# A change to a kernel

A Trainium2 kernel in raw Bass. Each change is traced through the code before it is run; then its result is given, and at the end why.

## The inputs

From the reference program:

~~~python
D_MODEL = 1024
BATCH = 1
SEQ = 256
DEPTH = 2
HEAD_DIM = 64
ROT_DIM = HEAD_DIM // 4
ROPE_THETA = 500000.0
NORM_EPS = 1e-6
MIX_WIDTH = D_MODEL
S5_WIDTH = MIX_WIDTH // 2
S5_GROUP = 16
S5_GROUPS = S5_WIDTH // S5_GROUP
S5_STATE = 64
MOBA_WIDTH = MIX_WIDTH - S5_WIDTH
MOBA_HEADS = MOBA_WIDTH // HEAD_DIM
MOBA_BLOCK = 256
MOBA_TOPK = 3
MOBA_QCHUNK = 32
EVEN_SPLITS = (S5_WIDTH, MOBA_WIDTH, MOBA_WIDTH, MOBA_WIDTH)
EVEN_PROJ = sum(EVEN_SPLITS)
RWKV_WIDTH = MIX_WIDTH // 2
RWKV_HEADS = RWKV_WIDTH // HEAD_DIM
RWKV_W_LORA = 64
RWKV_A_LORA = 64
RWKV_G_LORA = 128
RWKV_GN_EPS = 64e-5
RWKV_SPLITS = (RWKV_WIDTH, RWKV_WIDTH, RWKV_WIDTH, RWKV_W_LORA, RWKV_A_LORA, RWKV_G_LORA)
RWKV_PROJ = sum(RWKV_SPLITS)
DSA_WIDTH = MIX_WIDTH - RWKV_WIDTH
DSA_HEADS = DSA_WIDTH // HEAD_DIM
DSA_IDX_HEADS = 4
DSA_IDX_DIM = HEAD_DIM
DSA_TOPK = 256
DSA_QBLOCK = 128
DSA_SPLITS = (DSA_WIDTH, HEAD_DIM, HEAD_DIM, DSA_IDX_HEADS * DSA_IDX_DIM, DSA_IDX_DIM, DSA_IDX_HEADS)
~~~

The reference program's inputs, by name, type and shape:

~~~text
x: float32 [1, 256, 1024]
e_norm_mix: float32 [1, 1024]
e_w_in: float32 [1, 1024, 2048]
s5_a_re: float32 [1, 32, 64]
s5_a_im: float32 [1, 32, 64]
s5_log_dt: float32 [1, 32]
s5_b_re: float32 [1, 32, 64, 16]
s5_b_im: float32 [1, 32, 64, 16]
s5_c_re: float32 [1, 32, 16, 64]
s5_c_im: float32 [1, 32, 16, 64]
s5_d: float32 [1, 512]
s5_glu_w: float32 [1, 512, 512]
s5_glu_b: float32 [1, 512]
e_w_out: float32 [1, 1024, 1024]
e_norm_ffn: float32 [1, 1024]
ffn_w_gate: float32 [1, 1024, 2816]
ffn_w_up: float32 [1, 1024, 2816]
ffn_w_down: float32 [1, 2816, 1024]
o_norm_mix: float32 [1, 1024]
o_w_in: float32 [1, 1024, 2756]
rwkv_mu: float32 [1, 1792]
rwkv_w0: float32 [1, 512]
rwkv_w_up: float32 [1, 64, 512]
rwkv_a0: float32 [1, 512]
rwkv_a_up: float32 [1, 64, 512]
rwkv_g_up: float32 [1, 128, 512]
rwkv_k_k: float32 [1, 512]
rwkv_k_a: float32 [1, 512]
rwkv_r_k: float32 [1, 8, 64]
rwkv_ln_w: float32 [1, 512]
rwkv_ln_b: float32 [1, 512]
o_w_out: float32 [1, 1024, 1024]
o_norm_ffn: float32 [1, 1024]
moe_router: float32 [1, 1024, 8]
moe_w_gate: float32 [1, 8, 1024, 3584]
moe_w_up: float32 [1, 8, 1024, 3584]
moe_w_down: float32 [1, 8, 3584, 1024]
final_norm: float32 [1024]
~~~

## The kernel

This version passes the check below. Parts that the changes do not touch are left out, as marked.

~~~python
import math
from contextlib import ExitStack
import numpy as np
import concourse.bass as bass
from concourse import mybir
D, T, P = 1024, 256, 128
KD, NT = D // P, T // P
HD, HEADS = 64, 8
MW = HEADS * HD
KM = MW // P
G5, C5, N5 = 32, 16, 64
R5, LC = G5 // 2, 4
N4 = T // LC
FFN, FFE, NE = 2816, 3584, 8
FB = 512
# ... lines 16 to 19 left out
CAP = 96
# ... lines 21 to 26 left out
PAIR_SLOTS = 3
# ... lines 28 to 41 left out
def constants():
# ... lines 43 to 47 left out
    out["ones"] = np.ones((P, P), f)
# ... lines 49 to 52 left out
    out["time"] = np.broadcast_to(np.arange(T, dtype=f), (P, T)).copy()
# ... lines 54 to 71 left out
    out["earlier"] = (r < c).astype(f)
# ... lines 73 to 75 left out
    cos, sin = np.ones((P, T), f), np.zeros((P, T), f)
# ... lines 77 to 116 left out
def trunk(nc, a, consts_dram, out):
    f32, i32 = mybir.dt.float32, mybir.dt.int32
    ALU, ACT, AX = mybir.AluOpType, mybir.ActivationFunctionType, mybir.AxisListType.X
    ADD, SUB, MUL = ALU.add, ALU.subtract, ALU.mult
    v, act_, pe_ = nc.vector, nc.scalar, nc.tensor
# ... lines 122 to 125 left out
    def sem(name):
        if name not in sems:
            sems[name] = ctx.enter_context(nc.semaphore(name))
        return sems[name]
    STEPS = {"s5_prep": ["s5_raw", "pcol_first", "s5_angle", "s5p_ready", "s5_turns", "s5_powers", "s5_b", "u_scaled", "s5_gt",
                         "frac_ready", "h_ready", "s5_states", "out_hi0", "out_hi1", "glu_raw"],
             "s5_turned": ["s5_raw_T", "c_T", "K_done"],
             "s5_pool": ["s5_zero"],
# ... lines 134 to 140 stand in the diff
        return sem(of), STEPS[of].index(name) + 1
    f32r = mybir.dt.float32r
    spans = [("ring", PAIR_SLOTS * KD * FB), ("ring2", (SLOTS - PAIR_SLOTS) * KD * FB), ("arena", ARENA), ("yT", KD * T)]
    with ExitStack() as views:
        ring_r, ring2_r, arena_r, yT_r = (views.enter_context(nc.sbuf_tensor(n + "_r", [P, w], f32r)) for n, w in spans)
    ring, ring2, arena, yT_flat = (sb(n, w) for n, w in spans)
    coff, ncon = const_layout()
    NHEAD, NFIRST = coff["time"][0], coff["perm"][0]
    con = sb("con", ncon)
    hT = sb("hT", KD * T)[:, :].rearrange("p (k t) -> p k t", k=KD)
    xnT = sb("xnT", KD * T)[:, :].rearrange("p (k t) -> p k t", k=KD)
    yT = yT_flat[:, :].rearrange("p (k t) -> p k t", k=KD)
    pcol = sb("pcol", NVEC)
    bank = [ctx.enter_context(nc.psum_tensor(f"bank{i}", [P, 512], f32)) for i in range(8)]
    def C(name):
        o, n = coff[name]
        return con[:, o:o + n]
# ... lines 158 to 168 left out
    L0, end = carve(arena, 0, [("uT", KM * T), ("qT", KM * T), ("kT", KM * T), ("V", NT * MW),
                               ("um", 4 * T), ("pT", 512), ("Hre", R5 * 5 * C5), ("Him", R5 * 5 * C5), ("G", R5 * P),
                               ("X", R5 * N4), ("w2", R5 * N4), ("pow", 2 * R5 * 5), ("prm", 8 * R5)])
    assert end <= ARENA, end
    free_slots = (5 - PAIR_SLOTS) * KD * FB
    pre, end = carve(ring2, free_slots, [("xtok", NT * D), ("small", 16 * P), ("vecs", P), ("tl", P), ("B", 512),
                                        ("Cn", 512), ("Bz", 2 * R5 * 32), ("GT", R5 * N4)])
    assert end <= (SLOTS - PAIR_SLOTS) * KD * FB
# ... lines 177 to 265 left out
    def flat(ap):
        return ap.rearrange("p a b -> p (a b)")
# ... lines 268 to 272 left out
    L1, end = carve(arena, 0, L1_LAYOUT)
# ... lines 274 to 276 left out
    sc, end = carve(ring, 0, [("lw", KM * T), ("L", KM * T), ("Em", KM * T), ("KK", KM * T), ("A", KM * T),
# ... lines 278 to 280 left out
    sc6, end = carve(ring2, (6 - PAIR_SLOTS) * KD * FB, [("Z", MW), ("U", MW), ("S", MW // 2), ("Slam", MW // 2), ("ya", MW),
# ... lines 282 to 306 left out
    MOE_LAYOUT = [("xtok", NT * D), ("htok", NT * D), ("xhi", NT * D), ("ht", 2 * FM), ("onehot", 2 * NT * CAP),
# ... lines 308 to 313 left out
    MO, end = carve(arena, 0, MOE_LAYOUT)
# ... lines 315 to 321 left out
    hsq = MO["xhi"].rearrange("p (k t) -> p k t", k=KD)
# ... lines 323 to 325 left out
    mtok = MO["xtok"].rearrange("p (t d) -> p t d", t=NT)
    htok = MO["htok"].rearrange("p (t d) -> p t d", t=NT)
    onehot = MO["onehot"][:, 0:NT * CAP].rearrange("p (t s) -> p t s", t=NT)
# ... lines 329 to 345 left out
    router = MO["router"].rearrange("p (k e) -> p k e", k=KD)
    lg, e1, e2, t16, sel, gate, rank = (MO[n].rearrange("p (t e) -> p t e", t=NT) for n in (
# ... lines 348 to 381 left out
    def _(sp):
# ... lines 383 to 452 left out
        sp.wait_ge(*step("work_ready"))
# ... lines 454 to 462 left out
    def _(pool):
        pl = nc.gpsimd
        chain = [0]
        def link(ins):
            chain[0] += 1
            ins.then_inc(sem("pool_chain"), 1)
            pool.wait_ge(sem("pool_chain"), chain[0])
# ... lines 470 to 473 left out
        for t in range(NT):
            for dst, src in ((Kh, shf[:, 4:8, :]), (Bh, Ag)):
                for ci in range(2):
                    c = 2 * t + ci
                    cs_ = slice(CHUNK * c, CHUNK * c + CHUNK)
                    pl.tensor_tensor(dst[:, :, cs_], src[:, :, cs_],
                                     lam[:, :, c:c + 1].to_broadcast([P, KM, CHUNK]), MUL).then_inc(
# ... lines 481 to 484 left out
            pl.tensor_tensor(mk, mk, pair_mask[:, None, :].to_broadcast([P, HEADS, P]), MUL).then_inc(
# ... lines 486 to 514 left out
    def _(act):
# ... lines 516 to 525 left out
        def link(ins):
            chain[0] += 1
            ins.then_inc(sem("act_chain"), 1)
            act.wait_ge(sem("act_chain"), chain[0])
        def norm(n, h_ready):
            for i in range(4):
                h_ready(i)
                act_.activation(flat(xnT[:, 2 * i:2 * i + 2, :]), flat(hT[:, 2 * i:2 * i + 2, :]),
                                ACT.Square).then_inc(sem("sq_done"), 1)
            act.wait_ge(sem("ss_done"), n + 1)
            act_.activation(rstd[:, :], ss_bank(n), ACT.Sqrt, scale=1.0 / D, bias=C("eps")).then_inc(
                sem("rms_done"), 1)
        act.wait_ge(*step("pcol_first"))
        for h in range(2):
            for i in (2 * h, 2 * h + 1):
                act.wait_ge(sem("x_T"), i + 1)
                act_.activation(flat(hT[:, 2 * i:2 * i + 2, :]), bank[1 + i][:, :], ACT.Copy).then_inc(sem("x_copied"), 1)
# ... lines 543 to 550 left out
        act_.activation(s5t["half"], prm[:, 5, :], ACT.Sin, scale=TWO_PI / 2).then_inc(step("s5_sin")[0], 1)
        for i in range(4):
            act_.activation(flat(xnT[:, 2 * i:2 * i + 2, :]), flat(hT[:, 2 * i:2 * i + 2, :]), ACT.Square).then_inc(
                sem("sq_done"), 1)
        act.wait_ge(sem("ss_done"), 1)
        act_.activation(rstd[:, :], ss_bank(0), ACT.Sqrt, scale=1.0 / D, bias=C("eps")).then_inc(sem("rms_done"), 1)
        act.wait_ge(sem("vecs_T"), 2)
        act_.activation(pcol[:, VECS[0][1]:NVEC], bank[6][:, VECS[0][1]:NVEC], ACT.Copy).then_inc(step("pcol_ready")[0], 1)
# ... lines 559 to 561 left out
        def decays():
# ... lines 563 to 565 left out
            act_.activation(d0[:, :, :, 1:N4], prm[:, 7, :].rearrange("p (a b) -> p b a", b=2)[:, :, :, None].to_broadcast(
                [P, 2, R5 // 2, N4 - 1]), ACT.Copy).then_inc(
# ... lines 568 to 576 left out
        def tables():
# ... lines 578 to 581 left out
            act_.activation(s5w["ct"], frac, ACT.Sin, scale=-TWO_PI, bias=C("half_pi")).then_inc(
                step("table_ready")[0], 1)
        def attention(u, base, p, pT, o_dst):
            if u >= 2:
                act.wait_ge(sem("pv_done"), base + u - 1)
                act_.activation(o_dst(u - 2), bank[7][:, 0:P], ACT.Copy).then_inc(sem("o_copied"), 1)
# ... lines 588 to 595 left out
            if 1 <= u <= UNITS:
                act.wait_ge(sem("pt_done"), base + u)
                n = 2 * P * (unit(u - 1, base)[1] + 1)
                act_.activation(pT[:, 0:n], bank[7][:, 0:n], ACT.Copy).then_inc(sem("pt_copied"), 1)
        p0 = att["p"].rearrange("p (b j n) -> p b j n", b=2, j=2)
        p_even = att0["p"].rearrange("p (b j n) -> p b j n", b=2, j=2)
        for what, i in plan:
            if what == "C":
                act.wait_ge(*step("c_T"))
                act_.activation(HP[0][:, :, 0:C5], bank[2][:, 0:T].rearrange("p (r c) -> p r c", c=C5), ACT.Copy)
                act_.activation(HP[1][:, :, 0:C5], bank[2][:, T:2 * T].rearrange("p (r c) -> p r c", c=C5), ACT.Copy,
                                scale=-1.0).then_inc(step("c_copied")[0], 1)
                decays()
                spread_b()
            elif what == "X":
                for h in range(2):
                    act.wait_ge(sem("X_done"), h + 1)
                    act_.activation(L0["X"][:, 512 * h:512 * h + 512], bank[3 + h][:, :], ACT.Copy).then_inc(
                        sem("X_copied"), 1)
            elif what == "G":
                for h in range(4):
                    act.wait_ge(sem("G_done"), h + 1)
                    act_.activation(L0["G"][:, 512 * h:512 * h + 512], bank[h % 2][:, :], ACT.Copy).then_inc(
                        sem("G_copied"), 1)
                tables()
            elif what == "K":
                act.wait_ge(*step("K_done"))
                for g in range(P // C5):
                    last = act_.activation(KB[:, :, :, g, :].rearrange("p k j c -> p (k j) c"),
                                           bank[4][:, 0:T].rearrange("p (x c) -> p x c", c=C5), ACT.Copy,
                                           scale=C("group")[:, g:g + 1])
                last.then_inc(step("kernel_ready")[0], 1)
            elif what == "y":
# ... lines 629 to 631 left out
                act_.activation(Y5[:, 8 * i:8 * i + 8, 1:N4], bank[3 * i][:, :].rearrange(
                    "p (r n) -> p r n", r=8)[:, :, 1:N4], ACT.Copy).then_inc(sem("Y5_copied"), 1)
            elif what == "v" and i == 1:
                act.wait_ge(sem("proj_done"), 6)
                act_.activation(V0[:, 1, :], bank[PROJ_BANK[5]][:, :], ACT.Copy).then_inc(sem("proj_copied"), 1)
            elif what == "proj":
# ... lines 638 to 640 left out
                act_.activation(dst, bank[PROJ_BANK[i]][:, :], ACT.Copy).then_inc(sem("proj_copied"), 1)
# ... lines 642 to 653 left out
        def split_hi(n, x):
# ... lines 655 to 659 left out
            act_.activation(pair(h, src.shape[1])[0], src, ACT.Copy).then_inc(sem("hi_done"), 1)
# ... lines 661 to 665 left out
        def raw_norm(m, gname, behind_two=None, behind_squares=None):
            for i in range(2):
                scaled_hi(m, gname, i)
            for i in range(4):
# ... lines 670 to 673 left out
                act_.activation(flat(xnT[:, 2 * i:2 * i + 2, :]), flat(hT[:, 2 * i:2 * i + 2, :]),
                                ACT.Square).then_inc(sem("sq_done"), 1)
# ... lines 676 to 678 left out
            act_.activation(rstd[:, :], ss_bank(m), ACT.Sqrt, scale=1.0 / D, bias=C("eps")).then_inc(
                sem("rms_done"), 1)
        def split_xn(m, i):
            act.wait_ge(sem("xn_done"), 2 * m + i + 1)
            act.wait_ge(sem("pair_used"), FIRST_HALF[m] + i + 1)
            act_.activation(flat(XHI[m][:, 4 * i:4 * i + 4, :]), flat(xnT[:, 4 * i:4 * i + 4, :]), ACT.Copy).then_inc(
# ... lines 685 to 688 left out
        act_.activation(ghi, L0["um"], ACT.Copy).then_inc(step("glu_hi")[0], 1)
# ... lines 690 to 695 left out
        for h in range(3, 2 * len(ffn_steps) + 3):
# ... lines 697 to 709 left out
            if kind == "up":
# ... lines 711 to 714 left out
                act_.activation(flat(hhi[:, (c + 1) % 2, 0:w]), hprod[:, 0:w * T], ACT.Copy).then_inc(sem("hhi_done"), 1)
# ... lines 716 to 725 left out
        def odd_copy(p):
# ... lines 727 to 731 left out
            act_.activation(raw[:, n % 2, :, 1:T + 1], b[:, :].rearrange("p (k t) -> p k t", k=2), ACT.Copy).then_inc(
# ... lines 733 to 750 left out
        for t in range(NT):
            act_.activation(Vd[:, t, :], bank[2][:, T * t + HD:T * t + 2 * HD], ACT.Copy)
            act_.activation(wi[:, t, :], bank[2][:, T * t + P + HD:T * t + P + HD + 4], ACT.Copy,
                            scale=4 ** -0.5 * HD ** -0.5).then_inc(sem("kv_copied"), 1)
# ... lines 755 to 762 left out
        for dst, name in ((L1["lnw"], "rwkv_ln_w"), (L1["lnb"], "rwkv_ln_b")):
            act.dma_start(dst, a[name][0:1, :].to_broadcast([P, MW])).then_inc(sem("lora_loaded"), 16)
# ... lines 765 to 774 left out
        act_.activation(flat(Em), flat(Lc), ACT.Exp, scale=-DECAY)
        act_.activation(flat(Lc), flat(Lc), ACT.Exp, scale=DECAY)
        act_.activation(flat(lw), flat(lw), ACT.Exp, scale=DECAY).then_inc(step("exps_done")[0], 1)
# ... lines 778 to 780 left out
        def kk_wide():
            act.wait_ge(*step("kk_inv"))
            act_.activation(sc["tmp"].rearrange("p (i d) -> p i d", d=HD),
                            L1["st8"][:, 0:16][:, :, None].to_broadcast([P, 16, HD]), ACT.Copy).then_inc(
                step("kk_wide")[0], 1)
        def sparse_copy():
            act.wait_ge(*step("sparse0_done"))
            act.wait_ge(sem("shifted"), 7)
            for b in range(2):
                last = act_.activation(sparse_out[:, 512 * b:512 * b + 512], bank[b][:, :], ACT.Copy)
# ... lines 791 to 797 left out
        def yc_copy(t):
            act.wait_ge(sem("yc_T"), t + 1)
            act_.activation(yT[:, 0:KM, t * P:t * P + P], bank[6][:, :].rearrange("p (k n) -> p k n", k=KM),
                            ACT.Copy).then_inc(sem("yc_copied"), 1)
        for t in range(NT):
            act.wait_ge(sem("A_done"), 3 * t + 3)
            for j in range(2):
                last = act_.activation(MK[:, :, j, :, :], bank[4 + j][:, :].rearrange("p (f m n) -> p f m n", f=KM, m=2),
                                       ACT.Copy)
# ... lines 807 to 809 left out
            for i, n in enumerate(("Vt", "Kt", "Bt", "At")):
                act.wait_ge(sem("tok_T"), 4 * t + i + 1)
                act_.activation(sc[n], bank[6 + i % 2][:, :], ACT.Copy).then_inc(sem("tok_copied"), 1)
# ... lines 813 to 815 left out
            act_.activation(sc["GV"], bank[0][:, :], ACT.Copy).then_inc(sem("GV_copied"), 1)
            act.wait_ge(sem("WT_done"), t + 1)
            act_.activation(WT[:, 1], bank[7][:, 0:T].rearrange("p (f n) -> p f n", f=KM), ACT.Copy).then_inc(
                sem("WT_copied"), 1)
            act.wait_ge(sem("gate_done"), t + 1)
            act_.activation(sc["gs"], bank[3][:, :], ACT.Copy)
            act_.activation(L1["bon"], bank[7][:, T:T + HEADS], ACT.Copy).then_inc(sem("gate_copied"), 1)
            for ci in range(2):
                c, R = 2 * t + ci, slice(CHUNK * ci, CHUNK * ci + CHUNK)
                act.wait_ge(*((sem("U_done"), c) if c else (sem("U0_done"), 1)))
                act_.activation(sc["U"][R, 0:T], Ubank[0][R, :], ACT.Copy).then_inc(sem("U_copied"), 1)
            act.wait_ge(sem("ya_done"), t + 1)
            act_.activation(sc["yb"], sc["ya"], ACT.Square).then_inc(sem("ya_squared"), 1)
            act.wait_ge(sem("gn_var"), t + 1)
            act_.activation(st8[:, 2, :], st8[:, 1, :], ACT.Sqrt, scale=1.0 / HD, bias=C("gn_eps")).then_inc(
                sem("gn_std"), 1)
        yc_copy(NT - 1)
        act.dma_start(router, a["moe_router"][0].rearrange("(k p) e -> p k e", p=P)).then_inc(
# ... lines 834 to 853 stand in the diff
                act_.activation(htok[:, t, 512 * i:512 * i + 512], bank[4 + 2 * t + i][:, :], ACT.Copy).then_inc(
                    sem("htok_copied"), 1)
        def gather_copy():
            for i, b in enumerate(GATHER_BANKS):
                last = act_.activation(xg[:, 2 * i:2 * i + 2, :],
                                       bank[b][:, 0:2 * CAP].rearrange("p (k s) -> p k s", k=2), ACT.Copy)
            last.then_inc(sem("xg_copied"), 1)
        def y_store(n):
            act.wait_ge(sem("Y_copied"), 2 * n + 1)
            act.wait_ge(sem("Y_side"), n)
            act.dma_start(rows_dram[(n - 1) * CAP:n * CAP, :], MO["Y"][0:CAP, :]).then_inc(sem("x_in_Y_out"), 16)
        def y_main(n):
            if not isinstance(n, int):
                act.wait_ge(sem("x_in_Y_out"), 16 * NE)
            elif n > 1:
                act.wait_ge(sem("x_in_Y_out"), 16 * n)
            else:
                act.wait_ge(sem("x_stored"), 32)
            act.wait_ge(sem("block_used"), NEB * n)
            act_.activation(*y_sides(2), ACT.Copy)
# ... lines 874 to 883 stand in the diff
        def run_item(it, peeled=False):
            if not peeled:
                y_main(it)
                if isinstance(it, int):
                    y_store(it)
            for j, (kind, c, x) in enumerate(expert_blocks):
                if kind == "gate" and x == halves(c) - 1:
# ... lines 891 to 900 left out
        act.wait_ge(*step("work_ready"))
# ... lines 902 to 906 left out
        act_.activation(MO["m12"][:, 14:15], C("eps"), ACT.Sqrt)
        for t in range(NT):
            act.wait_ge(sem("acc_final"), t + 1)
            link(act_.activation(MO["xtok"][:, t * D:t * D + D], htok[:, t, :], ACT.Square,
                                 accum_out=MO["m12"][:, 8 + t:9 + t]))
            act_.activation(MO["m12"][:, 10 + t:11 + t], MO["m12"][:, 8 + t:9 + t], ACT.Sqrt, scale=1.0 / D,
                            bias=C("eps")).then_inc(sem("final_rms"), 1)
    @block.vector
    def _(dve):
        chain = [0]
        def link(ins):
            chain[0] += 1
            ins.then_inc(sem("dve_chain"), 1)
            dve.wait_ge(sem("dve_chain"), chain[0])
        ar, ai, dts = small[0], small[1], small[2]
        dve.wait_ge(sem("s5_a_loaded"), 16 * 4)
        v.tensor_copy(small[3].rearrange("r (s p) -> r s p", s=2), dts[:, 0:2][:, :, None].to_broadcast([R5, 2, N5])).then_inc(
# ... lines 924 to 933 left out
        def scale_xn(gname):
            for k in range(KD):
                last = v.scalar_tensor_tensor(xnT[:, k, :], hT[:, k, :], col(gname, k), rstd[:, :], MUL, MUL)
                if k % 4 == 3:
                    last.then_inc(sem("xn_done"), 1)
# ... lines 939 to 1006 left out
        for i in range(4):
            last = v.tensor_tensor(xnT[:, 2 * i:2 * i + 2, :], yT[:, 2 * i:2 * i + 2, :],
                                   rstd[:, None, :].to_broadcast([P, 2, T]), MUL)
            if i % 2:
                last.then_inc(sem("xn_done"), 1)
# ... lines 1012 to 1048 left out
        link(v.tensor_tensor(cols(frac), C("time")[:, None, None, 0:N4].to_broadcast(shc),
                             prm[:, 6, :].rearrange("p (a b) -> p b a", b=2)[:, :, :, None].to_broadcast(shc), MUL))
# ... lines 1051 to 1117 left out
        for what, i in plan:
# ... lines 1119 to 1242 left out
        def odd_copy(p):
            dve.wait_ge(*odd_ready(p))
            b, i = bank[ODD_BANKS[p]], ODD_PAIRS[p]
            if i < 7:
                ins = by_rstd(raw[:, shift_place(i) % 2, :, 1:T + 1], b)
            elif i < 10:
                ins = by_rstd(draw[:, 2 * i - 14:2 * i - 12, :], b)
            else:
                v.tensor_tensor(draw[:, 6, :], b[:, 0:T], rstd[:, :], MUL)
                ins = v.tensor_tensor(draw[0:HD + 4, 7, :], b[0:HD + 4, T:2 * T], rstd[0:HD + 4, :], MUL)
            ins.then_inc(sem("odd_copied"), 1)
# ... lines 1254 to 1275 left out
        def index_scores(t):
# ... lines 1277 to 1281 left out
            for h in range(1, 4):
                ins = v.scalar_tensor_tensor(acc, relu[:, h, 0:nk], wi[:, t, h:h + 1], acc, MUL, ADD)
                if h < 3:
                    link(ins)
                else:
                    ins.then_inc(sem("acc_done"), 1)
# ... lines 1288 to 1395 left out
        for t in range(NT):
            for hh in range(2):
                fs = slice(2 * hh, 2 * hh + 2)
                dve.wait_ge(sem("A_done"), 3 * t + hh + 1)
                for j in range(2):
                    v.tensor_tensor(MB4[:, fs, j, :], bank[2 * hh + j][:, 0:T].rearrange("p (f x) -> p f x", f=2),
                                    pair_mask[:, None, :].to_broadcast([P, 2, P]), MUL)
                    v.tensor_tensor(T4[:, fs, j, :], bank[2 * hh + j][:, T:T + P].rearrange("p (f n) -> p f n", f=2),
                                    C("level1")[:, None, :].to_broadcast([P, 2, CHUNK]), MUL)
                    last = v.tensor_tensor(TT5[:, fs, j, :],
                                           bank[2 * hh + j][:, T + P:2 * T].rearrange("p (f n) -> p f n", f=2),
                                           C("level1T")[:, None, :].to_broadcast([P, 2, CHUNK]), MUL)
                last.then_inc(sem("A_copied"), 1)
                dve.wait_ge(sem("A_copied"), 2 * t + hh + 1)
                hs_ = slice(4 * hh, 4 * hh + 4)
                eye = C("eye")[:, None, :].to_broadcast([P, 4, CHUNK])
                v.tensor_tensor(TT[:, hs_, :], TT[:, hs_, :], eye, ADD)
                v.tensor_tensor(Tm[:, hs_, :], Tm[:, hs_, :], eye, ADD).then_inc(sem("T_ready"), 1)
            for n, m in enumerate(LEVELS[1:]):
                for hh in range(2):
                    q = (t * 5 + n) * 2 + hh
                    dve.wait_ge(sem("Z_done"), q + 1)
                    v.tensor_tensor(Zm[:, 4 * hh:4 * hh + 4, :], bank[3 * hh][:, 0:T].rearrange("p (h n) -> p h n", h=4),
                                    C(f"level{m}")[:, None, :].to_broadcast([P, 4, CHUNK]), MUL).then_inc(
# ... lines 1420 to 1430 left out
            if t == 0:
                dve.wait_ge(*step("sparse0_copied"))
                link(v.tensor_tensor(hT[:, :, 0:P], hT[:, :, 0:P], sparse_out.rearrange("p (k n) -> p k n", k=KD), ADD))
            dve.wait_ge(sem("lora_loaded"), 16 * 5)
            for ci in range(2):
                c, R = 2 * t + ci, slice(CHUNK * ci, CHUNK * ci + CHUNK)
# ... lines 1437 to 1441 left out
                if c < NCH - 1:
# ... lines 1443 to 1449 left out
                    link(v.tensor_tensor(Slam, Sc, lam[:, :, c + 1:c + 2].to_broadcast([P, KM, HD]), MUL))
# ... lines 1451 to 1458 left out
            for j in range(2):
                last = v.tensor_tensor(ya4[:, :, j, :], yp[j], st_j[:, 0, j, :][:, :, None].to_broadcast([P, KM, HD]), ADD)
# ... lines 1461 to 1463 left out
                dve.wait_ge(sem("yc_T"), t)
            v.tensor_tensor(sc["yq"], sc["ya"], P1, MUL)
            dve.wait_ge(sem("ya_squared"), t + 1)
            v.tensor_reduce(st8[:, 1, :], sc["yb"].rearrange("p (h n) -> p h n", h=HEADS), AX, ADD).then_inc(
                sem("gn_var"), 1)
            dve.wait_ge(sem("gn_std"), t + 1)
            link(v.reciprocal(st8[:, 3, :], st8[:, 2, :]))
# ... lines 1471 to 1482 stand in the diff
        dve.wait_ge(sem("logits_done"), 1)
        cp(m12[:, 8:10], bank[7][:, NT * NE:NT * NE + NT]).then_inc(sem("ss_done"), 1)
        link(cp(flat(lg), bank[7][:, 0:NT * NE]))
        def first_max(e_out, x, m):
            link(v.tensor_reduce(m, x, AX, ALU.max))
            link(v.tensor_tensor(e_out, x, m[:, :, None].to_broadcast([P, NT, NE]), ALU.is_equal))
            link(v.tensor_tensor_scan(flat(t16), C("restart8"), flat(e_out), 0.0, MUL, ADD))
            link(v.scalar_tensor_tensor(flat(e_out), flat(t16), 1.0, flat(e_out), ALU.is_le, MUL))
        first_max(e1, lg, m12[:, 0:2])
        link(v.scalar_tensor_tensor(flat(lg), flat(e1), -3.0e38, flat(lg), MUL, ADD))
        first_max(e2, lg, m12[:, 2:4])
        v.tensor_tensor(flat(sel), flat(e1), flat(e2), ADD).then_inc(step("sel_ready")[0], 1)
        dve.wait_ge(sem("rms_done"), 4)
        link(v.reciprocal(m12[:, 12:14], m12[:, 10:12]))
        link(v.tensor_tensor(m12[:, 2:4], m12[:, 2:4], m12[:, 0:2], SUB))
        v.tensor_tensor(m12[:, 2:4], m12[:, 2:4], m12[:, 12:14], MUL).then_inc(step("m12_done")[0], 1)
        link(v.tensor_scalar(flat(t16), flat(sel), -1.0, 4096.0, ADD, MUL))
# ... lines 1500 to 1509 stand in the diff
        link(v.tensor_tensor(m12[:, 4:6], m12[:, 4:6], m12[:, 6:8], MUL))
        link(v.tensor_tensor(gate, e1, m12[:, 6:8][:, :, None].to_broadcast([P, NT, NE]), MUL))
        link(v.tensor_tensor(e2, e2, m12[:, 4:6][:, :, None].to_broadcast([P, NT, NE]), MUL))
        link(v.tensor_tensor(flat(gate), flat(gate), flat(e2), ADD))
        link(v.tensor_scalar(cnt[:, 1, :], cnt[:, 0, :], CAP + 0.5, None, ALU.is_gt))
        for n in range(2, -(-T // CAP)):
            link(v.scalar_tensor_tensor(cnt[:, 1, :], cnt[:, 0, :], n * CAP + 0.5, cnt[:, 1, :], ALU.is_gt, ADD))
        link(v.tensor_tensor_scan(cnt[:, 2, :], C("ones")[:, 0:NE], cnt[:, 1, :], float(NE), MUL, ADD))
        link(v.tensor_tensor(cnt[:, 3, :], cnt[:, 2, :], cnt[:, 1, :], SUB))
# ... lines 1519 to 1522 left out
        link(v.tensor_tensor(oh, item, cnt[:, 3, :][:, None, :].to_broadcast(sh3), ALU.is_ge))
        link(v.tensor_tensor(ohx, item, cnt[:, 2, :][:, None, :].to_broadcast(sh3), ALU.is_lt))
        link(v.tensor_tensor(oh, oh, ohx, MUL))
        off = MO["off"].rearrange("p (i e) -> p i e", e=NE)
        link(v.tensor_tensor(off, item, cnt[:, 3, :][:, None, :].to_broadcast(sh3), SUB))
        link(v.tensor_scalar(off, off, 1.0, float(CAP), ADD, MUL))
        link(v.tensor_tensor(off, off, oh, MUL))
        link(v.tensor_tensor(oh, oh, first, ADD))
        link(v.tensor_tensor(ohx, oh, C("expert")[:, None, :].to_broadcast(sh3), MUL))
        link(v.tensor_reduce(MO["ef"][:, 0:ITEMS], ohx, AX, ADD))
        link(cp(MO["ef"][:, ITEMS:ITEMS + 1], cnt[:, 2, NE - 1:NE]))
        v.tensor_copy(work_list[:, :], MO["ef"]).then_inc(step("work_ready")[0], 1)
        link(v.tensor_reduce(MO["offi"], MO["off"].rearrange("p (i e) -> p i e", e=NE), AX, ADD))
        for t in range(NT):
            link(v.tensor_tensor(ohx, oh, rank[:, t, :][:, None, :].to_broadcast(sh3), MUL))
            link(v.tensor_reduce(slotp[:, t, 0:ITEMS], ohx, AX, ADD))
            link(v.tensor_tensor(slotp[:, t, 0:ITEMS], slotp[:, t, 0:ITEMS], MO["offi"], SUB))
            link(v.tensor_tensor(ohx, oh, gate[:, t, :][:, None, :].to_broadcast(sh3), MUL))
# ... lines 1541 to 1552 left out
        link(v.tensor_scalar(time0, C("time")[0:CAP, :], float(-T), None, ADD))
        def y_side(n):
# ... lines 1555 to 1565 left out
            for i in range(2):
                y, hi, lo = (x[0:CAP, FB * i:FB * i + FB] for x in (MO["Y"], Yhi, Ylo))
# ... lines 1568 to 1571 left out
        def find_tokens(it):
            n = bass.ds(it + 1, 1)
            for t in range(NT):
                last = v.tensor_scalar(mine[:, t, :], C("time")[:, 0:CAP], slotp[:, t, n], None, ALU.is_equal)
            last.then_inc(sem("find"), 1)
            dve.wait_ge(sem("find"), FIND * it + 1)
            for a in range(4):
                for b in range(CAP // 32):
# ... lines 1580 to 1583 left out
            v.tensor_tensor(picked, mineT0[0:CAP, :], time0, MUL).then_inc(sem("find"), 1)
            dve.wait_ge(sem("find"), FIND * it + 3)
            at = MO["m12"][0:CAP, 0:1]
# ... lines 1587 to 1590 left out
            v.tensor_copy(token_of[0:CAP, :], at).then_inc(sem("find"), 1)
# ... lines 1592 to 1639 left out
        def run_item(it, peeled=False):
# ... lines 1641 to 1646 left out
            for j, (kind, c, x) in enumerate(expert_blocks):
# ... lines 1648 to 1655 left out
                if kind == "up" and c == 1 and x:
                    if scattered_by_products(it):
# ... lines 1658 to 1660 left out
                        v.tensor_scalar(mineT[0:CAP, :], mineT0[0:CAP, :], 1.0, None, MUL).then_inc(
# ... lines 1662 to 1693 left out
    def _(pe):
# ... lines 1695 to 1697 left out
        ident = C("ident")
# ... lines 1699 to 1705 left out
        def turn_vecs(b, n):
            pe_.transpose(b[:, 0:n], pre["vecs"][0:n, :], ident[0:n, 0:n]).then_inc(sem("vecs_T"), 1)
# ... lines 1708 to 1716 left out
        def keep_warm(b, n):
            for _ in range(n):
                pe_.matmul(b[:, 0:2 * P], ident, con[:, 0:2 * P], start=True, stop=True)
        def norm(n):
            spare = bank[0 if n else 6]
            keep_warm(spare, WARM["norm_in"][n])
            for k in range(KD):
                if k % 2 == 0:
                    pe.wait_ge(sem("sq_done"), 4 * n + k // 2 + 1)
# ... lines 1726 to 1728 left out
        def square_sums(n, i):
            pe.wait_ge(sem("sq_done"), 4 * n + i + 1)
            for k in (2 * i, 2 * i + 1):
                last = pe_.matmul(ss_bank(n), C("ones"), xnT[:, k, :], start=(k == 0), stop=(k == KD - 1),
                                  skip_group_check=True)
# ... lines 1734 to 1914 left out
        for what, i in plan:
            if what in S5_STEPS and what != "out":
                S5_STEPS[what]()
            elif what == "proj":
                if i == 0:
                    pe.wait_ge(sem("vecs_loaded"), 16 * (len(VECS) - 1))
                    turn_vecs(bank[6], NVEC)
                    pe.wait_ge(sem("xn_done"), 2)
# ... lines 1923 to 2081 left out
        def whole_half(n, x, b, first_bank_done):
            loaded(n)
            pe.wait_ge(sem("xn_done"), 6)
# ... lines 2085 to 2113 left out
        for t in range(NT):
            pe_.transpose(bank[2][:, T * t:T * t + P], draw[:, 4, t * P:t * P + P], ident)
            pe_.transpose(bank[2][:, T * t + P:T * t + P + HD + 4], draw[0:HD + 4, 7, t * P:t * P + P],
                          ident[0:HD + 4, 0:HD + 4]).then_inc(sem("kv_T"), 1)
# ... lines 2118 to 2142 left out
        def project_sparse(w):
# ... lines 2144 to 2150 left out
            for i in range(KD):
                last = pe_.matmul(bank[i // 4][:, (i % 4) * P:(i % 4) * P + P],
                                  view(NOUT + i // 4)[:, KM + w, (i % 4) * P:(i % 4) * P + P],
                                  yT[:, KM + w, 0:P], start=(w == 0 and i % 4 == 0), stop=(w == KM - 1),
                                  skip_group_check=True)
# ... lines 2156 to 2242 left out
        for t in range(NT):
# ... lines 2244 to 2294 left out
            def hcol(f, j):
                return slice((2 * f + j) * HD, (2 * f + j) * HD + HD)
            def jcol(f, j):
                return slice(T * j + f * HD, T * j + f * HD + HD)
# ... lines 2299 to 2321 left out
            for j in range(2):
                for f in range(KM):
                    for R, A in zip(ROWS, ACROSS):
                        last = pe_.matmul(Ubank[j][R, HD * f:HD * f + HD], TT[A, 2 * f + j, :], sc["GV"][A, jcol(f, j)],
                                          start=(f == 0), stop=False, skip_group_check=True)
            last.then_inc(sem("U0_done"), 1)
            for f in range(KM):
                for j in range(2):
                    for R in ROWS:
                        last = pe_.matmul(Ybank[j][R, HD * f:HD * f + HD], MK[R, f, j, 1, :], sc["Vt"][R, hcol(f, j)],
                                          start=(f == 0), stop=False, skip_group_check=True)
            last.then_inc(sem("y0_done"), 1)
            for ci in range(2):
                c = 2 * t + ci
                R = ROWS[ci]
                tR = slice(CHUNK * c, CHUNK * c + CHUNK)
                if c:
# ... lines 2339 to 2342 left out
                    for f in range(KM):
                        for j, rows in enumerate(ROWS):
                            last = pe_.matmul(Ubank[j][R, HD * f:HD * f + HD], WT[rows, ci, f, :], Sc[rows, f, :],
                                              start=False, stop=(f == KM - 1), skip_group_check=True)
                    last.then_inc(sem("U_done"), 1)
                if c < NCH - 1:
                    for f in range(KM):
                        for j, rows in enumerate(ROWS):
                            pe_.matmul(bank[0][rows, HD * f:HD * f + HD], sc["Kt"][R, hcol(f, j)],
                                       sc["Vt"][R, hcol(f, j)], start=(f == 0), stop=False, skip_group_check=True)
                if c:
                    for f in range(KM):
                        for j, rows in enumerate(ROWS):
                            last = pe_.matmul(Ybank[j][R, HD * f:HD * f + HD], AR[rows, f, 1, tR], Sc[rows, f, :],
                                              start=False, stop=False, skip_group_check=True)
# ... lines 2358 to 2360 left out
                if c < NCH - 1:
                    for f in range(KM):
                        for j, rows in enumerate(ROWS):
                            last = pe_.matmul(bank[0][rows, HD * f:HD * f + HD], sc["Bt"][R, hcol(f, j)],
                                              sc["U"][R, jcol(f, j)], start=False, stop=(f == KM - 1),
                                              skip_group_check=True)
# ... lines 2367 to 2369 left out
                for f in range(KM):
                    for j in range(2):
                        last = pe_.matmul(Ybank[j][R, HD * f:HD * f + HD], MB[R, f, j, 1, :], sc["U"][R, jcol(f, j)],
                                          start=False, stop=(f == KM - 1), skip_group_check=True)
            last.then_inc(sem("y_done"), 1)
        EARLY = 5
        pe.wait_ge(sem("gate_copied"), NT)
        project_sparse_late(range(EARLY))
        yc_transpose(NT - 1)
        pe.wait_ge(sem("ya_done"), NT)
# ... lines 2380 to 2401 stand in the diff
            for k in range(KD):
                last = pe_.transpose(bank[b0 + k // 4][:, (k % 4) * P:(k % 4) * P + P], src[:, k, t * P:t * P + P], ident)
# ... lines 2404 to 2419 stand in the diff
                    last = pe_.matmul(bank[GATHER_BANKS[k // 2]][:, (k % 2) * CAP:(k % 2) * CAP + CAP],
                                      mtok[:, t, k * P:k * P + P], onehot[:, t, :], start=(t == 0),
                                      stop=(t == 1))
            last.then_inc(sem("gather_done"), 1)
        def scatter(t, b=6):
            for i in range(2):
                cols = slice(FB * i, FB * i + FB)
                pe_.matmul(bank[b + i][:, :], mineT[0:CAP, t * P:t * P + P], Yhi[0:CAP, cols], start=True, stop=False)
                last = pe_.matmul(bank[b + i][:, :], mineT[0:CAP, t * P:t * P + P], Ylo[0:CAP, cols], start=False,
                                  stop=True)
            last.then_inc(sem("scatter_done"), 1)
# ... lines 2431 to 2436 stand in the diff
            for i in range(n):
                for m in range(3):
                    pe_.matmul(bank[b + i][QUAD[m], 0:FM], x(m), w[:, FB * i:FB * i + FM], start=start, stop=stop,
                               skip_group_check=True)
            side = w.rearrange("p (i n) -> p i n", i=n)[:, :, FM:FB]
            for m in range(3):
                i, o = side_place(m) if n == 2 else (0, P * m)
                last = pe_.matmul(bank[b + i][QUAD[3], o:o + n * P].rearrange("p (i n) -> p i n", i=n), x(m), side,
                                  start=start and o == 0, stop=stop, skip_group_check=True)
# ... lines 2446 to 2493 left out
        pe.wait_ge(*step("work_ready"))
# ... lines 2495 to 2522 left out
~~~

## The check

Each version is built for the chip and then run in the instruction-level simulator with its race detector on. The run must end, and the outputs must be finite and agree with the reference within bounds. A version can fail by a data race, a semaphore race, a deadlock, NaN or inf, wrong values, a read of memory that it has not written, or a refusal by the build. The simulator fills memory that was never written with NaN and refuses most reads of bytes that still belong to an earlier tile.

## Change 1, to the kernel above

~~~diff
--- before.py
+++ after.py
@@ -134,7 +134,7 @@
              "s5_act": ["xw_first", "xw_all", "s5_sin", "pcol_ready", "c_copied", "d0_ready", "b_spread", "table_ready", "kernel_ready", "glu_hi"],
              "rwkv_prep": ["first_lo", "kk_raw", "L_done", "kk_inv", "rk_done", "tilde_half", "tilde_done"],
              "rwkv_act": ["kk_sq", "kk_norm", "exps_done", "kk_wide", "sparse0_copied"],
-             "routing": ["sel_ready", "m12_done", "work_ready"],
+             "routing": ["hsq_summed", "sel_ready", "m12_done", "count_read", "work_ready"],
              "rwkv_turned": ["kk_ss", "kk_back", "sparse0_done"]}
     def step(name):
         of = [k for k in STEPS if name in STEPS[k]][0]
@@ -834,20 +834,21 @@
             sem("router_loaded"), 16)
         act.dma_start(MO["gfin"], a["final_norm"].rearrange("(o d) -> o d", o=1).to_broadcast([P, D])).then_inc(
             sem("gfin_loaded"), 16)
+        def xtok_copy(i):
+            for t in range(NT):
+                act.wait_ge(sem("xtok_T"), 2 * i + t + 1)
+                act_.activation(mtok[:, t, 512 * i:512 * i + 512], bank[2 * t + i][:, :], ACT.Copy).then_inc(
+                    sem("xtok_copied"), 1)
         for i in range(4):
             act.wait_ge(sem("h_added"), 9 + i)
             act_.activation(flat(hsq[:, 2 * i:2 * i + 2, :]), flat(hT[:, 2 * i:2 * i + 2, :]), ACT.Square).then_inc(
                 sem("sq_done"), 1)
+            if i == 2:
+                xtok_copy(0)
         act.wait_ge(sem("ss_done"), 4)
         act_.activation(MO["m12"][:, 10:12], MO["m12"][:, 8:10], ACT.Sqrt, scale=1.0 / D, bias=C("eps")).then_inc(
             sem("rms_done"), 1)
-        act.wait_ge(*step("m12_done"))
-        act_.activation(MO["m12"][:, 4:6], MO["m12"][:, 2:4], ACT.Exp).then_inc(sem("m12_exp"), 1)
-        for t in range(NT):
-            for i in range(2):
-                act.wait_ge(sem("xtok_T"), 2 * t + i + 1)
-                act_.activation(mtok[:, t, 512 * i:512 * i + 512], bank[2 * t + i][:, :], ACT.Copy,
-                                scale=MO["m12"][:, 12 + t:13 + t]).then_inc(sem("xtok_copied"), 1)
+        xtok_copy(1)
         def htok_copy(t):
             for i in range(2):
                 act.wait_ge(sem("htok_T"), 2 * t + i + 1)
@@ -874,10 +875,15 @@
             act_.activation(MO["Y"][0:CAP, 0:FM], bank[4][0:CAP, 0:FM], ACT.Copy).then_inc(sem("Y_copied"), 1)
             act_.activation(MO["Y"][0:CAP, FB:FB + FM], bank[5][0:CAP, 0:FM], ACT.Copy).then_inc(sem("Y_copied"), 1)
         htok_copy(0)
+        act.wait_ge(*step("m12_done"))
+        act_.activation(MO["m12"][:, 4:6], MO["m12"][:, 2:4], ACT.Exp).then_inc(sem("m12_exp"), 1)
         act.wait_ge(sem("gather_done"), 1)
         gather_copy()
         htok_copy(1)
-        act.wait_ge(sem("xtok_copied"), 4)
+        for t in range(NT):
+            act_.activation(mtok[:, t, :], mtok[:, t, :], ACT.Copy, scale=MO["m12"][:, 12 + t:13 + t]).then_inc(
+                sem("xtok_copied"), 1)
+        act.wait_ge(sem("xtok_copied"), 6)
         act.dma_start(x_dram[0:T, :].rearrange("(t p) d -> p t d", p=P), mtok).then_inc(sem("x_stored"), 16)
         act.wait_ge(sem("zero_row"), 1)
         act.dma_start(x_dram[T:T + 1, :], MO["Y"][0:1, :]).then_inc(sem("x_stored"), 16)
@@ -1471,12 +1477,22 @@
             link(v.tensor_tensor(yq3, yq3, st8[:, 3, :][:, :, None].to_broadcast([P, HEADS, HD]), MUL))
             dve.wait_ge(sem("p2_ready"), t + 1)
             v.tensor_tensor(sc["yq"], sc["yq"], sc["P2"], ADD).then_inc(sem("bonus_used"), 1)
+        def add_hsq(i):
+            dve.wait_ge(sem("sq_done"), 12 + i + 1)
+            ins = v.tensor_tensor(flat(hsq[:, 0:2, :]), flat(hsq[:, 0:2, :]), flat(hsq[:, 2 * i:2 * i + 2, :]), ADD)
+            if i == 3:
+                ins.then_inc(step("hsq_summed")[0], 1)
+            else:
+                link(ins)
         for i in range(4):
             add_h(i, bank[2 + i], 9 + i)
             dve.wait_ge(sem("h_added"), 9 + i)
             for k in (2 * i, 2 * i + 1):
                 last = v.tensor_scalar(xnT[:, k, :], hT[:, k, :], col("o_norm_ffn", k), None, MUL)
             last.then_inc(sem("xn_done"), 1)
+            if i > 1:
+                add_hsq(i - 1)
+        add_hsq(3)
         def cp(dst, src):
             return v.tensor_copy(dst, src)
         m12 = MO["m12"]
@@ -1500,10 +1516,13 @@
         dve.wait_ge(sem("rank_done"), 1)
         link(v.tensor_tensor(flat(rank), bank[6][:, 0:NT * NE], flat(t16), ADD))
         for t in range(NT):
-            last = v.tensor_scalar(onehot[:, t, :], C("time")[:, 0:CAP], rank[:, t, 0:1], None, ALU.is_equal)
+            last = v.tensor_scalar(onehot[:, t, :], C("time")[:, 0:CAP], rank[:, t, 0:1], m12[:, 12 + t:13 + t],
+                                   ALU.is_equal, MUL)
+        last.then_inc(sem("onehot_ready"), 1)
         cnt = MO["cnt"].rearrange("p (a e) -> p a e", a=4)
-        cp(cnt[:, 0, :], bank[6][:, NT * NE:NT * NE + NE]).then_inc(sem("onehot_ready"), 1)
-        dve.wait_ge(sem("onehot_ready"), 1)
+        dve.wait_ge(sem("rank_done"), 2)
+        cp(cnt[:, 0, :], bank[7][:, 0:NE]).then_inc(step("count_read")[0], 1)
+        dve.wait_ge(*step("count_read"))
         dve.wait_ge(sem("m12_exp"), 1)
         link(v.tensor_scalar(m12[:, 6:8], m12[:, 4:6], 1.0, None, ADD))
         link(v.reciprocal(m12[:, 6:8], m12[:, 6:8]))
@@ -2380,22 +2399,28 @@
         project_sparse_late(range(EARLY, KD))
         pe.wait_ge(sem("yc_copied"), NT)
         pe.wait_ge(sem("o_copied"), 2 * UNITS)
+        def turn_scaled(k):
+            for t in range(NT):
+                last = pe_.transpose(bank[2 * t + k // 4][:, (k % 4) * P:(k % 4) * P + P], xnT[:, k, t * P:t * P + P], ident)
+                if k % 4 == 3:
+                    last.then_inc(sem("xtok_T"), 1)
         def route_part(i):
             if not i:
                 pe.wait_ge(sem("router_loaded"), 16)
-            for what, ready, n in (("logits", "xn_done", 6), ("squares", "sq_done", 12)):
-                pe.wait_ge(sem(ready), n + i + 1)
+            pe.wait_ge(sem("xn_done"), 6 + i + 1)
+            for t in range(NT):
+                for k in (2 * i, 2 * i + 1):
+                    pe_.matmul(bank[7][:, t * NE:t * NE + NE], xnT[:, k, t * P:t * P + P], router[:, k, :],
+                               start=(k == 0 and t == 0), stop=(k == KD - 1), skip_group_check=True)
+            if i == 3:
+                pe.wait_ge(*step("hsq_summed"))
                 for t in range(NT):
-                    for k in (2 * i, 2 * i + 1):
-                        tc, end = slice(t * P, t * P + P), (k == KD - 1)
-                        if what == "logits":
-                            last = pe_.matmul(bank[7][:, t * NE:t * NE + NE], xnT[:, k, tc], router[:, k, :],
-                                              start=(k == 0 and t == 0), stop=end, skip_group_check=True)
-                        else:
-                            last = pe_.matmul(bank[7][:, NT * NE + t:NT * NE + t + 1], hsq[:, k, tc], C("ones")[:, 0:1],
-                                              start=False, stop=end, skip_group_check=True)
-            if i == 3:
+                    for k in range(2):
+                        last = pe_.matmul(bank[7][:, NT * NE + t:NT * NE + t + 1], hsq[:, k, t * P:t * P + P],
+                                          C("ones")[:, 0:1], start=False, stop=(k == 1), skip_group_check=True)
                 last.then_inc(sem("logits_done"), 1)
+            for k in (2 * i, 2 * i + 1):
+                turn_scaled(k)
         out_projection(NOUT, route_part)
         route_part(3)
         def to_tokens(src, t, b0, done):
@@ -2404,16 +2429,15 @@
                 if k % 4 == 3:
                     last.then_inc(sem(done), 1)
         pe.wait_ge(sem("h_added"), 12)
+        to_tokens(hT, 0, 4, "htok_T")
+        keep_warm(bank[6], 3)
+        pe.wait_ge(*step("sel_ready"))
+        pe_.matmul(bank[6][:, 0:2 * NE], C("earlier"), flat(sel), start=True, stop=False, skip_group_check=True)
+        pe_.matmul(bank[6][:, NE:2 * NE], C("ones"), sel[:, 0, :], start=False, stop=True, skip_group_check=True).then_inc(
+            sem("rank_done"), 1)
         for t in range(NT):
-            to_tokens(xnT, t, 2 * t, "xtok_T")
-        pe.wait_ge(*step("sel_ready"))
-        pe_.matmul(bank[6][:, 0:NE], C("earlier"), sel[:, 0, :], start=True, stop=True)
-        pe_.matmul(bank[6][:, NE:2 * NE], C("ones"), sel[:, 0, :], start=True, stop=False)
-        pe_.matmul(bank[6][:, NE:2 * NE], C("earlier"), sel[:, 1, :], start=False, stop=True)
-        pe_.matmul(bank[6][:, 2 * NE:3 * NE], C("ones"), sel[:, 0, :], start=True, stop=False)
-        pe_.matmul(bank[6][:, 2 * NE:3 * NE], C("ones"), sel[:, 1, :], start=False, stop=True).then_inc(
-            sem("rank_done"), 1)
-        to_tokens(hT, 0, 4, "htok_T")
+            last = pe_.matmul(bank[7][:, 0:NE], C("ones"), sel[:, t, :], start=(t == 0), stop=(t == NT - 1))
+        last.then_inc(sem("rank_done"), 1)
         def gather_first():
             for k in range(KD):
                 for t in range(NT):
@@ -2431,6 +2455,7 @@
         pe.wait_ge(sem("xtok_copied"), 2 * NT)
         pe.wait_ge(sem("onehot_ready"), 1)
         gather_first()
+        pe.wait_ge(*step("count_read"))
         to_tokens(hT, 1, 6, "htok_T")
         def by_tokens(b, x, w, start, stop):
             n = w.shape[1] // FB
~~~

### Trace

1. Hunks in order.
- STEPS: "routing" gains `hsq_summed` and `count_read`, making five values.
- ACT: `xtok_copy(i)` copies banks 2t+i unscaled to `mtok`, first after square i=2 and again after the rms Sqrt.
- ACT later: Exp moves behind `htok_copy(0)`. An in-place scale of `mtok` follows `htok_copy(1)`, with the wait now `xtok_copied` 6.
- DVE: `add_hsq` folds `hsq` blocks 1, 2 and 3 into block 0.
- DVE: `onehot` is multiplied by `m12[:, 12+t]`, and the count comes from bank 7 after `rank_done` 2.
- PE: `turn_scaled(k)` runs inside `route_part`, writing banks 0 to 3. Squares shrink to two matmuls per t.
- PE: rank matmuls merge in bank 6, with the total in bank 7. `to_tokens(hT,0,4)` and `keep_warm(bank[6],3)` come before them.
- PE: a `count_read` wait stands before `to_tokens(hT,1,6)`.

2. Routing values. Does DVE increment in list order? `add_hsq(3)` gives 1, `sel` gives 2, the `m12[:, 2:4]` multiply gives 3, the `cnt` copy gives 4 and `work_list` gives 5. One engine makes all five, in the order of the list, and every visible waiter uses `step(...)`, so the renumbering follows by itself. Closed.

3. `add_hsq`. Calls: DVE trip i=2 calls add_hsq(1), trip 3 calls add_hsq(2), then add_hsq(3) follows. The waits are `sq_done` 14, 15 and 16. The old PE code waited 12+i+1 for square i, so the base of 12 holds. Value 14 covers blocks 0 and 1. The running sum in block 0 is held by `link` between adds, and the last add increments `hsq_summed`. PE reads block 0 only after that wait. Each matmul contracts 128 partitions for k=0 and 1, so the eight k blocks are all counted once: block pairs (0,2,4,6) and (1,3,5,7) sum onto 0 and 1. Closed.

4. Bits in bank 7. Logits start only at k=0, t=0; the square columns 16 and 17 use start=False. The Trainium skill's PSUM page says `first_mm` clears the bits of the whole bank on the written quadrants, and a matmul without it overwrites where clear. M is 128, so all quadrants are cleared. Column 16+t is overwritten at k=0 and added at k=1. No other start in bank 7 stands between: `turn_scaled` goes to banks 0 to 3. Closed.

5. `turn_scaled` against out-projection banks. DVE reads bank[2+i] in `add_h(i, bank[2 + i], 9 + i)`. route_part(0) waits `xn_done` 7, made after add_h(0), so bank 2 has been read when k=0, t=1 writes it. k=4 comes in route_part(2) behind `xn_done` 9, which follows add_h(1), so bank 3 is free. Banks 0 and 1 take t=0. Their former users are the recurrence and the sparse product; PE has waited `gate_copied` NT and `ya_done` NT, and the sparse copy was consumed before the t=0 recurrence. Whether `out_projection` itself touches bank 0 or 1 is in left-out lines; the printed `add_h` consumes only banks 2 to 5.

6. `xtok_T` counts. k=3 increments for t=0 and t=1, giving 1 and 2; k=7 gives 3 and 4. ACT waits 2i+t+1 and reads bank[2t+i]: 1→bank 0, 2→bank 2, 3→bank 1, 4→bank 3. PE wrote the same bank 2t+k//4. While ACT reads bank 0 after value 1, PE may be on bank 2 and then 1 or 3: no shared bank. Destination `512*i` holds k=4i to 4i+3. Closed.

7. Deadlock across the loop. ACT after square i=2 blocks on `xtok_T` 2, from route_part(1), which needs only `xn_done` 8. DVE trip 2 increments `xn_done` 9 before add_hsq(1), which wants square 1. Trip 3 wants square 2, already issued ahead of `xtok_copy(0)`. add_hsq(3) wants square 3, which ACT reaches once value 2 arrives. route_part(3) waits `hsq_summed` before the k=6,7 transposes, and ACT asks for `xtok_T` 3 only after `ss_done` 4, which follows `logits_done`. No cycle.

8. Early write of `mtok`. It lies in the arena, formerly written after all squares; now after `h_added` 11. Does any reader of the older arena layout remain? `yT`, `hT`, `xnT` and the rings are other tensors. The printed L1 users (`shf`, `bon`, `lnw` and `st8` among them) end in or before the recurrence loop, before DVE's `add_h`. Any arena operand inside `out_projection` would be in left-out lines; printed projections take `view(...)` and `yT`. Closed on the printed lines.

9. Rank values. `earlier` × flat(sel) writes columns 0:16 with start, then `ones` × sel0 adds to 8:16, whose bits are set. Tile 0 has earlier·sel0 and tile 1 has earlier·sel1 + ones·sel0, as before. Count: bank 7 columns 0:8 get ones·sel0 + ones·sel1, the old column block 16:24. Bank 7's logits were copied by DVE with `link(cp(flat(lg)...))` before `sel_ready`, and the squares copy stands ahead on the same FIFO queue. `keep_warm` writes bank 6 after `yc_copied` NT and before the rank start. Closed.

10. Bank 6 and 7 collisions. After `rank_done` 1 DVE reads bank 6 while PE writes bank 7, which are different banks. DVE reads bank 7 only after `rank_done` 2. PE next writes 6 and 7 in `to_tokens(hT,1,6)`, behind `count_read`, later in DVE order than the linked bank 6 read. `GATHER_BANKS` is left out, but `gather_copy` has no wait ahead of `to_tokens(hT,1,6)`. If the list held 6 or 7, the kernel above would overwrite gathered data, and it passes. Banks 4 and 5 take `to_tokens(hT,0,4)` after `h_added` 12, so add_h(2) and add_h(3) have finished.

11. `onehot`. The two pointer scalars, `rank` and `m12`, are both fp32; the skill's VectorE page demands one shared dtype. m12[:, 12:14] was written by a linked reciprocal. The one-hot entry becomes rstd of token p in tile t, times unscaled `mtok`: the same product as scaled `mtok` times 1. `onehot_ready` rides the second op and the first precedes it in FIFO. Closed.

12. In-place scale. ACT writes `mtok` after waiting `gather_done` 1, so PE has finished reading it. Its own earlier copies are ordered because PE waited `xtok_copied` 2·NT = 4 before gathering, so ACT's read after its own write has a semaphore path. `m12` 12:14 is covered by `m12_done`. The copies give 4 and the scales 6; PE's wait for 4 cannot be met by a scale, which itself waits on the gather. The DMA to `x_dram` waits 6, so it stores scaled rows. Closed.

13. Second deadlock check. ACT `htok_copy(0)` needs `htok_T` 2, made before PE waits `sel_ready`. Then Exp needs `m12_done`; DVE waits `rms_done` 4, given before `xtok_copy(1)`. DVE's `m12_exp` wait stands after `onehot_ready` and `count_read`, so neither PE wait depends on Exp. ACT then waits `gather_done`, and `htok_copy(1)` needs `count_read`, which needs only `rank_done` 2. It runs through.

14. Weighing. No printed line gives a fault. The riskiest new access is PE's transposes into bank 2 and bank 3 while the out projection is unfinished, closed by `pe.wait_ge(sem("xn_done"), 6 + i + 1)`, which follows `add_h` of those banks. The remaining doubt lies in left-out uses of banks 0 and 1 or of the arena inside `out_projection`. The forecast is a pass.

Verdict before the run: it passes the check (chance of passing: 86 in 100).

### Result

The version passed the check. It also gave the right result on a Trainium2 chip.

## Why change 1 passed

A near version failed with a data race:

~~~text
PsumBankConflict: PSUM bank conflict (core 0): DVE READ(bank6) and the earlier PE WRITE(bank6) both use PSUM bank 6, partitions 0-31, and nothing orders them: the earlier instruction is PE instruction #3832 and engine DVE is only synchronized with PE instructions through #3831.
Prior Instruction I-8064 :  PE Matmult out=[dt.float32@bank6_set+16:[[512, 128], [1, 8]]] in=[dt.float32@arena_set+13002:[[14120, 128], [1, 8]], dt.float32@con_set+128:[[3718, 128], [1, 128]]] start_tensor_calc=False stop_tensor_calc=True tile_size=(128, 128) tile_position=(0, 0)  update:S[rank_done]++1
[cut]
~~~

From that version to this one:

~~~diff
--- before.py
+++ after.py
@@ -1522,5 +1522,5 @@
         cnt = MO["cnt"].rearrange("p (a e) -> p a e", a=4)
         dve.wait_ge(sem("rank_done"), 2)
-        cp(cnt[:, 0, :], bank[6][:, NT * NE:NT * NE + NE]).then_inc(step("count_read")[0], 1)
+        cp(cnt[:, 0, :], bank[7][:, 0:NE]).then_inc(step("count_read")[0], 1)
         dve.wait_ge(*step("count_read"))
         dve.wait_ge(sem("m12_exp"), 1)
@@ -2433,12 +2433,10 @@
         keep_warm(bank[6], 3)
         pe.wait_ge(*step("sel_ready"))
-        sel0 = sel[:, 0:1, :].to_broadcast([P, 2, NE])
-        pe_.matmul(bank[6][:, NE:3 * NE].rearrange("p (t e) -> p t e", t=2), C("ones"), sel0, start=True, stop=False,
-                   skip_group_check=True)
-        pe_.matmul(bank[6][:, 0:2 * NE], C("earlier"), flat(sel), start=False, stop=True, skip_group_check=True).then_inc(
+        pe_.matmul(bank[6][:, 0:2 * NE], C("earlier"), flat(sel), start=True, stop=False, skip_group_check=True)
+        pe_.matmul(bank[6][:, NE:2 * NE], C("ones"), sel[:, 0, :], start=False, stop=True, skip_group_check=True).then_inc(
             sem("rank_done"), 1)
-        pe_.matmul(bank[6][:, 2 * NE:3 * NE], C("ones"), sel[:, 1, :], start=False, stop=True,
-                   skip_group_check=True).then_inc(sem("rank_done"), 1)
-        keep_warm(bank[7], 2)
+        for t in range(NT):
+            last = pe_.matmul(bank[7][:, 0:NE], C("ones"), sel[:, t, :], start=(t == 0), stop=(t == NT - 1))
+        last.then_inc(sem("rank_done"), 1)
         def gather_first():
             for k in range(KD):
~~~

The easiest place to break is the split rank result. PE now signals `rank_done` twice, and DVE starts `link(v.tensor_tensor(flat(rank), bank[6][:, 0:NT * NE], flat(t16), ADD))` after the first signal, while PE is still computing the counts.

The near version put the last count matmul in `bank[6][:, 2 * NE:3 * NE]`. The message shows it: output `bank6_set+16`, PE #3832, `update:S[rank_done]++1`, with DVE synchronized only through #3831. The DVE instruction is not printed. It is likely the rank add, since only the first increment had been waited for. Columns 0 to 15 and 16 to 23 are disjoint, but the bank is shared. The rule comes from the message and from the Trainium skill's PSUM page: order two engines by bank and quadrant, not by address.

Here both count matmuls write `bank[7][:, 0:NE]`, and DVE reads them only after `dve.wait_ge(sem("rank_done"), 2)`. Bank 7 is free by then: the copies of logits and squares precede `sel_ready`, for which PE waits. Later, `pe.wait_ge(*step("count_read"))` holds back `to_tokens(hT, 1, 6, "htok_T")`, which rewrites banks 6 and 7. The starting kernel signalled `rank_done` once, after all its bank 6 matmuls, so DVE never overlapped them.

The trace in hindsight. The forecast was right. Step 10 decided it: after `rank_done` 1, DVE reads bank 6 and PE writes bank 7, and `count_read` guards the rewrite of both. Step 9 supplies the other half, bank 7 emptied before `sel_ready`. Step 14 ranked the transposes into banks 2 and 3 as the riskiest access; that danger is closed too, but the near version failed on bank 6. Steps 5 and 8 rested partly on the left-out body of `out_projection`, and step 10 inferred `GATHER_BANKS` from the earlier kernel's pass. The clean simulator run settles these doubts for the simulator's check. The chip's right result shows no visible harm there.

To carry over. When one completion signal is split so that a reader can start before the producer's last matmuls, check that those matmuls write a different PSUM bank (or at least a different quadrant) from the one being read, even if the columns are disjoint. Also check that a later wait guards the next write of each bank.
